# A change to a kernel

A Trainium2 kernel in raw Bass. Each change is traced through the code before it is run; then its result is given, and at the end why.

## The inputs

From the reference program:

~~~python
D_MODEL = 1024
BATCH = 1
SEQ = 512
DEPTH = 1
DEC_BATCH = 8
DEC_SEQ = 8
PAST_LEN = 2048
PAGE_SIZE = 128
SW_HEADS = 8
SW_KV_HEADS = 2
SW_GROUP = SW_HEADS // SW_KV_HEADS
SW_HEAD_DIM = 64
WINDOW = 128
SW_BLOCK = 128
HG_HEADS = 4
HG_KEY_DIM = 128
HG_VAL_DIM = 128
HG_CHUNK = 64
MEM_LEN = 256
MX_HEADS = 4
MX_HEAD_DIM = 128
SW_Q = SW_HEADS * SW_HEAD_DIM
SW_KV = SW_KV_HEADS * SW_HEAD_DIM
HG_K = HG_HEADS * HG_KEY_DIM
HG_V = HG_HEADS * HG_VAL_DIM
MX_W = MX_HEADS * MX_HEAD_DIM
N_BRANCH = 3
IN_SIZES = (SW_Q, SW_KV, SW_KV, HG_K, HG_K, HG_V, HG_V, MX_W, N_BRANCH * D_MODEL)
IN_WIDTH = sum(IN_SIZES)
IN_OFFSETS = tuple(int(o) for o in np.cumsum(IN_SIZES)[:-1])
D_FF = ((8 * D_MODEL + 3 * 256 - 1) // (3 * 256)) * 256
ALPHA = (2.0 * DEPTH) ** 0.25
BETA = (8.0 * DEPTH) ** -0.25
LN_EPS = 1e-5
RMS_EPS = 1e-6
kernel_name = 'hybrid_swa_sink_hgrn2_memory_decode_step'
~~~

The reference program's inputs, by name, type and shape:

~~~text
x_prompt: float32 [1, 512, 1024]
x_sample: float32 [8, 8, 1024]
cache_k_win: float32 [1, 8, 128, 2, 64]
cache_v_win: float32 [1, 8, 128, 2, 64]
state_hgrn: float32 [1, 8, 4, 128, 128]
cache_mem_k: float32 [1, 8, 256, 4, 128]
cache_mem_v: float32 [1, 8, 256, 4, 128]
mem_prompt: float32 [1, 256, 1024]
ln0_w: float32 [1024]
ln0_b: float32 [1024]
w_in: float32 [1, 1024, 6400]
w_up_sw: float32 [1, 512, 1024]
w_up_hg: float32 [1, 512, 1024]
w_up_mx: float32 [1, 512, 1024]
sw_sinks: float32 [1, 8]
hg_lower_bound: float32 [2, 512]
hg_norm_w: float32 [1, 128]
w_mem_kv: float32 [1, 1024, 1024]
w_o: float32 [1, 1024, 1024]
ln1_w: float32 [1, 1024]
ln1_b: float32 [1, 1024]
w_ffn_in: float32 [1, 1024, 5632]
w_ffn_out: float32 [1, 2816, 1024]
ln2_w: float32 [1, 1024]
ln2_b: float32 [1, 1024]
~~~

## The kernel

This version passes the check below. Parts that the changes do not touch are left out, as marked.

~~~python
from contextlib import ExitStack
import numpy as np
import concourse.bass as bass
from concourse import mybir
F32 = mybir.dt.float32
F32R = mybir.dt.float32r
BF16 = mybir.dt.bfloat16
ALU = mybir.AluOpType
ACT = mybir.ActivationFunctionType
AX = mybir.AxisListType
P = 128
D = 1024
KT = D // P
SEQ, NB, NS = 512, 8, 8
T = SEQ + NB * NS
TH = T // 2
WIN, MEM = 128, 256
NBLK = SEQ // P
# ... lines 19 to 27 left out
C_SK, C_SV, C_HQ, C_HF, C_HI, C_HG, C_MQ, C_GATE = 512, 640, 768, 1280, 1792, 2304, 2816, 3328
# ... lines 29 to 68 left out
def weight_units():
    units, outs = [], {}
    def unit(name, k0, nk, c0, nc_):
        units.append((name, k0, nk, c0, nc_))
        return len(units) - 1
    def full(kind, idx, name, c0):
        u = unit(name, 0, KT, c0, P)
        for half in range(2):
            outs[kind, idx, half] = [(u, k, k) for k in range(KT)]
    order = []
    def plan(keys):
        order.extend(keys)
    for idx in range(8):
        u = unit("mem", 0, KT, idx * P, P)
        outs["mem", idx, 0] = [(u, k, k) for k in range(KT)]
        plan([("mem", idx, 0)])
    proj = [("sq", j, None) for j in range(4)] + [("sk", 0, C_SK), ("sv", 0, C_SV)]
    first = {"mq": C_MQ, "hq": C_HQ, "hf": C_HF, "hi": C_HI, "hg": C_HG}
# ... lines 87 to 93 stand in the diff
                full(f"gate{br}", cc, "w_in", C_GATE + GATE_OF[br] * D + cc * P)
                plan([(f"gate{br}", cc, 0), (f"gate{br}", cc, 1)])
            u = unit(f"up{br}", 0, 4, c * P, 2 * P)
            for cc in (c, c + 1):
                for half in range(2):
                    outs[f"up{br}", cc, half] = [(u, 2 * k + cc - c, k) for k in range(4)]
                    plan([(f"up{br}", cc, half)])
    last = None
    for c, half in halves_order(O_TAIL):
        if c != last:
            u, last = unit("w_o", 0, KT, c * P, P), c
        outs["o", c, half] = [(u, k, k) for k in range(KT)]
        plan([("o", c, half)])
    for j in range(FT_):
        for kind, c0 in (("fg", j * P), ("fu", FF + j * P)):
            full(kind, j, "ffn_in", c0)
        plan(ffn_order(j))
    for c, half in halves_order(Y_TAIL):
        if c in Y_PAIRED and half:
            outs["y", c, 1] = parts
            plan([("y", c, 1)])
            continue
        parts = []
        for k0 in range(0, FT_, 8):
            nk = min(8, FT_ - k0)
            u = unit("ffn_out", k0, nk, c * P, P)
            parts += [(u, k, k0 + k) for k in range(nk)]
        outs["y", c, half] = parts
        plan([("y", c, half)])
# ... lines 123 to 129 stand in the diff
        left, extras = [], list(extras)
        for u, _, _ in OUTS[key]:
            if u not in seen:
                seen.add(u)
                if u + 2 < len(UNITS):
                    (left if late == "all" else steps).append(("split_hi", u + 2))
                    (left if late else steps).append(("split_lo", u + 2))
                steps.extend(extras)
                extras = []
        steps.extend(extras)
        number[key] = len(number)
        steps.append(("out",) + key)
        return left
    att = [("ws",)] + [("w", n, g) for n in range(NBLK) for g in range(2)] + [("mp", n) for n in range(NBLK)]
    att += [("ms", 0), ("ms", 1)]
    hg = [None, None]
# ... lines 146 to 153 left out
    turns = []
    def slot(keys):
        s, left = state["pos"], []
        hgrn = state["side"] is hg
        if hgrn:
            if keys and OUTS[keys[0]][0][0] not in seen:
# ... lines 160 to 162 left out
                left = [("split_lo", u + 2)]
# ... lines 164 to 166 left out
        if keys:
            left += out(keys[0], late="lo")
            while turns:
                steps.append(turns.pop(0))
# ... lines 171 to 173 left out
        if not hgrn:
            part("N", s - 1)
        for key in keys[1:]:
            out(key)
        memory_sample = s < len(state["side"]) and state["side"][s] and state["side"][s][0] == "ms"
        for name, i in (("B", s - 1), ("Q", s), ("A", s)) if memory_sample else (("Q", s), ("B", s - 1), ("A", s)):
# ... lines 180 to 213 stand in the diff
            for kind in (f"gate{br}", f"up{br}"):
                for cc in (c, c + 1):
                    if kind[:4] == "gate" and cc == 0:
                        steps += [("branch", br, j) for j in range(4)]
                    if kind == "up2":
                        for half in range(2):
                            out((kind, cc, half))
                            steps.append(("mix", cc, half))
                        continue
                    after = state["pos"] - len(hg) - 2
                    two = (2 * after, 2 * after + 1) if after in (0, 1) else ()
                    steps += [("rms_squares", h) for h in two]
                    slot([(kind, cc, 0), (kind, cc, 1)])
                    steps += [("rms_sum", h) for h in two]
                    if 2 <= after < 6:
                        steps.append(("rms", after - 2))
    pending = []
    def summed():
        while pending:
            steps.append(pending.pop(0))
    def mean(ln, tail, half, c):
        return ("mean", ln, half, c, c == 0, c == (tail if half else KT - 1))
    for c, half in halves_order(O_TAIL):
# ... lines 237 to 244 stand in the diff
    out(first[0])
    steps += [("var", 1, 1), ("norm", 1, 1)]
    late = [out(first[1], late="all"), out(first[2], late="all")]
    out(first[3])
    steps += late[0]
    out(first[4])
    steps += late[1]
    out(first[5])
    for j in range(1, FT_):
# ... lines 254 to 260 stand in the diff
        pending.append(mean(2, Y_TAIL, half, c))
        if (c, half) == (KT - 1, 1):
            summed()
    summed()
    steps += [("center", 2, 1), ("store", 0), ("var", 2, 1), ("store", 1), ("store", 2), ("norm", 2, 1)]
    steps += [("store", i) for i in range(3, 6)]
    return steps, number
SCHEDULE, OUT_NO = schedule()
MAIN_BANKS = 3
# ... lines 270 to 275 stand in the diff
        Y_NO[1 + (_s[1] == "y"), _s[3], _s[2]] = len(Y_NO) + 1
OUT_CHUNKS = [(0, 128), (128, 128), (256, 32), (288, 128), (416, 96), (512, 64)]
def build_decoder_layer(nc, a, outs_):
    ctx = ExitStack()
    with ctx:
        place = {"at": 16512}
        def sb(name, shape, dt, offset=None):
            size = int(np.prod(shape[1:])) * mybir.dt.size(dt)
            if offset is None:
# ... lines 285 to 287 left out
        def sem(name):
            return ctx.enter_context(nc.semaphore(name))
        XH = sb("x_hi", [P, KT, T], F32R)
        XL = sb("x_lo", [P, KT, T], F32R)
        raw0 = place["at"]
        RAW = [sb(f"w_raw{i}", [P, 8, P], F32) for i in range(NRAW)]
        WL = [sb(f"w_lo{i}", [P, 8, P], F32R, raw0 + 4096 * i) for i in range(NRAW)]
        WH = [sb(f"w_hi{i}", [P, 8, P], F32R) for i in range(NHI)]
        IDENT = sb("ident", [P, P], F32)
        ONES = sb("ones", [P, P], F32)
        VEC = sb("vectors", [P, 64], F32)
# ... lines 299 to 308 left out
        EX = [sb(f"exp{i}", [P, TH], F32) for i in range(2)]
        sg0 = place["at"]
        SG = [sb(f"gate{i}", [P, TH], F32) for i in range(4)]
# ... lines 312 to 325 left out
        SQ = sb("sq", [P, 4, T], F32)
# ... lines 327 to 331 left out
        HG = sb("hg", [P, 4, T], F32)
        skv = place["at"]
        SK = sb("sk", [P, T], F32)
        SV = sb("sv", [P, NBLK + 1, P], F32)
# ... lines 336 to 369 left out
        SIN = [sb(f"sample_state{i}", [P, NB, P], F32, o) for i, o in enumerate((mkv, mq0))]
        SOUT = [sb(f"sample_state_new{i}", [P, NB, P], F32, o + 4096) for i, o in enumerate((mkv, mq0))]
        VB = [sb(f"v_by_batch{i}", [64, NB, P], F32, o) for i, o in enumerate((skv, hv0))]
# ... lines 373 to 376 left out
        GL = sb("hidden_lo", [P, FT_, T], F32R, arena + FT_ * T * 4)
        o = arena + 2 * FT_ * T * 4
        Y = sb("pre_norm", [P, KT, T], F32, o); o += KT * T * 4
        SQR = sb("squares", [P, KT, TH], F32, o); o += KT * TH * 4
        OUTT = [sb(f"out_tokens{i}", [P, D], F32, o + 4096 * i) for i in range(2)]
# ... lines 382 to 388 stand in the diff
        ident_in, vec_in, sink_in, attc_in, mask_in = (
            sem(n) for n in ("ident_in", "vec_in", "sink_in", "attc_in", "mask_in"))
        memx_in = [sem(f"memx_in{i}") for i in range(2)]
        xs_in = [sem(f"xs_in{i}") for i in range(5)]
        vecT_ready, setup_done, lb_shifted, lb_exp = (
            sem(n) for n in ("vecT_ready", "setup_done", "lb_shifted", "lb_exp"))
        x_var, x_rstd, x_scaled, xT_ready, x_lo_done = (
            sem(n) for n in ("x_var", "x_rstd", "x_scaled", "xT_ready", "x_lo_done"))
        memT_ready, mem_hi_done, turn_ready = sem("memT_ready"), sem("mem_hi_done"), sem("turn_ready")
        f_ready, logf_done, b_ready = sem("f_ready"), sem("logf_done"), sem("b_ready")
        cache_in, cacheT_ready, sample_q = sem("cache_in"), sem("cacheT_ready"), sem("sample_q")
        ring_in = [sem(f"ring_in{i}") for i in range(4)]
        ring_used, memK_turned, mkb_used, qm_ready = (
            sem(n) for n in ("ring_used", "memK_turned", "mkb_used", "qm_ready"))
        scores_ready, max_ready, p_exp, p_ready, pT_ready, pv_ready = (
            sem(n) for n in ("scores_ready", "max_ready", "p_exp", "p_ready", "pT_ready", "pv_ready"))
        d_ready, e_ready, ekq_ready, a_ready, a_sum, kT_ready, ho_ready = (
            sem(n) for n in ("d_ready", "e_ready", "ekq_ready", "a_ready", "a_sum", "kT_ready", "ho_ready"))
        vb_ready, state_decayed, kv_stored = (sem(n) for n in ("vb_ready", "state_decayed", "kv_stored"))
        state_in, state_out = ([sem(f"{n}{i}") for i in range(2)] for n in ("state_in", "state_out"))
        rms_sq, rms_sum, rms_rstd, branch_split = (
            sem(n) for n in ("rms_sq", "rms_sum", "rms_rstd", "branch_split"))
        mix_split, y_ready, mean_ready, centered, squared, var_ready, ln_rstd = (
# ... lines 412 to 417 stand in the diff
        vec = {n: VEC[:, 8 * i:8 * i + 8] for i, n in
               enumerate(("ln0_w", "ln0_b", "ln1_w", "ln1_b", "ln2_w", "ln2_b", "hg_lb"))}
        NORMW = VEC[:, 56:57]
        att_units = [s[1:] for s in SCHEDULE if s[0] == "A" and s[1] != "h"]
        att_no = {u: i for i, u in enumerate(att_units)}
        n_att = len(att_units)
        hg_units = [s[1:] for s in SCHEDULE if s[0] == "A" and s[1] == "h"]
        hg_no = {u: i for i, u in enumerate(hg_units)}
        first_use, last_use = {}, {}
        for key in ORDER:
            for n, (u, _, _) in enumerate(OUTS[key]):
# ... lines 429 to 432 left out
        def unit_used(eng, u):
            if u in inner_no:
                eng.wait_ge(w_used, inner_no[u])
            else:
                eng.wait_ge(out_ready, OUT_NO[last_use[u][0]] + 1)
        def main_bank(key):
            return OUT_NO[key] % MAIN_BANKS
        def out_saved(eng, key):
            eng.wait_ge(bank_free[main_bank(key)], OUT_NO[key] // MAIN_BANKS + 1)
        bank_use = {}
        def saved(eng, *what):
            bank, count = bank_use[what]
            eng.wait_ge(bank_free[bank], count)
        def moving(key, k):
            kind, _, half = key
            cols = slice(half * TH, half * TH + TH)
# ... lines 449 to 461 left out
        def f32(ap):
            return ap.bitcast(F32)
# ... lines 464 to 478 left out
                return [(raw[:, :, :].rearrange("p (k c) n -> p k (c n)", k=4), w)]
            return [(raw[:, 0:nk, :], w)]
        raw_count, raw_full = [0] * NRAW, {}
        for u in range(len(UNITS)):
            raw_count[u % NRAW] += 16 * len(unit_source(u))
# ... lines 484 to 489 stand in the diff
            return P if u[:2] == ("w", 0) else 0
        def keys_free(eng, b):
            eng.wait_ge(memK_turned, b + 1)
            if b >= 2:
                last = b - 2
                if last % 4 < 3:
                    eng.wait_ge(mkb_used, 3 * (last // 4) + last % 4 + 1)
                else:
                    eng.wait_ge(scores_ready, att_no["ms", last // 4] + 1)
        SILU = ("hq", "hg", "fg")
        gate_used_no = {key: i + 1 for i, key in enumerate(k for k in ORDER if k[0][:2] == "up")}
        def sig_dst(key):
            kind, idx, half = key
            cols = slice(half * TH, half * TH + TH)
# ... lines 504 to 510 left out
        def _(pe):
            uses = [0] * 8
            def take(bank, *what):
                if uses[bank]:
                    pe.wait_ge(bank_free[bank], uses[bank])
                uses[bank] += 1
                if what:
                    bank_use[what] = (bank, uses[bank])
                return BANK[bank]
            def main(key):
# ... lines 521 to 524 left out
                    return
                bank = take(main_bank(key))
                if kind == "mem":
                    saved(pe, "memx", 1, 0)
                    saved(pe, "memx", 1, 1)
                elif kind[:2] == "up":
# ... lines 531 to 538 stand in the diff
                n = MEM if kind == "mem" else TH
# ... lines 540 to 546 stand in the diff
                    pe.matmul(bank[:, 0:n], wl, hi, start=False, stop=False)
                    mm = pe.matmul(bank[:, 0:n], wh, hi, start=False, stop=(i == len(parts) - 1))
                    if last_use[u] == (key, i) and u in inner_no:
                        mm.then_inc(w_used, 1)
                mm.then_inc(out_ready, 1)
            def main_pair(c):
                keys = ("y", c, 0), ("y", c, 1)
                banks = [take(main_bank(key)) for key in keys]
                parts = OUTS[keys[0]]
# ... lines 556 to 562 stand in the diff
                            if u != unit:
                                continue
                            hi, lo = moving(keys[half], k)
                            wh, wl = WH[u % NHI][:, tile, :], WL[u % NRAW][:, tile, :]
                            pe.matmul(bank[:, 0:TH], wh, lo, start=(i == 0), stop=False)
                            pe.matmul(bank[:, 0:TH], wl, hi, start=False, stop=False)
                            mm = pe.matmul(bank[:, 0:TH], wh, hi, start=False, stop=(i == len(parts) - 1))
                            if last_use[u] == (keys[half], i) and u in inner_no:
                                mm.then_inc(w_used, 1)
                        if unit == parts[-1][0]:
                            mm.then_inc(out_ready, 1)
# ... lines 574 to 660 left out
            def values(u):
                kind, no = u[0], att_no[u]
                saved(pe, "pT", no, 0)
                if kind != "ms":
                    saved(pe, "pT", no, 1)
                ptf = PT[:].rearrange("p a c t -> p (a c t)")
                bank = take(V_, "pv", no)
                if kind == "w":
                    n, g = u[1:]
                    c0 = lo_of(u) // P
                    for kv in range(2):
                        for c in range(c0, 2):
                            mm = pe.matmul(bank[64 * kv:64 * kv + 64, 0:256], SV[:, n - 1 + c, 64 * kv:64 * kv + 64],
                                           PT[:, 2 * kv:2 * kv + 2, c, :], start=(c == c0), stop=(c == 1))
                elif kind == "ws":
                    for kv in range(2):
                        for b in range(NB):
                            r, c = b // 2, 2 * (b % 2) + kv
                            dst = bank[64 * kv:64 * kv + 64, 32 * b:32 * b + 32]
                            col = P * r + 32 * c
                            pe.matmul(dst, VC[:, b, 64 * kv:64 * kv + 64], ptf[:, col:col + 32],
                                      start=True, stop=False)
                            mm = pe.matmul(dst, SV[0:64, NBLK, 64 * kv:64 * kv + 64],
                                           ptf[0:64, 512 + col:512 + col + 32], start=False, stop=True)
                elif kind == "mp":
                    for h in range(4):
                        for c in range(2):
                            mm = pe.matmul(bank[:, P * h:P * h + P], MV[:, c, P * h:P * h + P], PT[:, h, c, :],
                                           start=(c == 0), stop=(c == 1))
                else:
                    for bl in range(4):
                        vals = ring_tile()
                        for h in range(4):
                            for c in range(2):
                                col = 32 * h + 8 * bl
                                mm = pe.matmul(bank[:, col:col + 8], vals[:, c, P * h:P * h + P],
                                               ptf[:, P * c + col:P * c + col + 8],
                                               start=(c == 0), stop=(c == 1))
                        if bl < 3:
                            mm.then_inc(ring_used, 1)
                mm.then_inc(pv_ready, 1)
            def hgrn_pairs(u):
                _, n, h = u
                no = hg_no[u]
                t0, w, levels = hg_cols(n)
                cols = slice(t0, t0 + w)
# ... lines 707 to 716 left out
            def hgrn_out(u):
                _, n, h = u
                no = hg_no[u]
                _, w, _ = hg_cols(n)
# ... lines 721 to 745 left out
            for s in SCHEDULE:
# ... lines 747 to 749 left out
                elif what == "setup":
                    pe.wait_ge(vec_in, 128)
                    pe.transpose(take(V_, "vec")[:, 0:57], VR[0:57, :], IDENT[0:57, 0:57]).then_inc(vecT_ready, 1)
# ... lines 753 to 805 left out
                elif what == "C":
                    (hgrn_out if rest[0] == "h" else values)(rest)
                elif what == "rms_sum":
                    h = rest[0]
                    for half in range(2):
                        pe.wait_ge(rms_sq, 2 * h + half + 1)
# ... lines 812 to 832 stand in the diff
                    t0, n = OUT_CHUNKS[i]
                    for j in range(2):
                        pe.wait_ge(ln_hi, 16 + 8 * (i // 3) + 4 * j + 4)
                        bank = take((S0_, T1_)[i % 2] if j else (S1_, V_)[i % 2], "outT", i, j)
                        for k in range(4):
                            mm = pe.transpose(bank[0:n, P * k:P * k + P], Y[:, 4 * j + k, t0:t0 + n], IDENT[:])
                    mm.then_inc(outT_ready, 1)
        @block.sync
        def _(sp):
# ... lines 842 to 844 left out
            for u in range(len(UNITS)):
                if u >= NRAW:
                    unit_used(sp, u - NRAW)
                for dst, src in unit_source(u):
                    sp.dma_start(dst, src).then_inc(raw_in[u % NRAW], 16)
# ... lines 850 to 857 left out
        def _(pool):
# ... lines 859 to 902 left out
            pool.memset(QM[:], 0.0).then_inc(pool_step, 1)
            pool.wait_ge(pool_step, 1)
# ... lines 905 to 912 left out
            def hgrn_distances(u):
                _, n, h = u
# ... lines 915 to 923 left out
                for i, m in enumerate(levels):
                    v = level_view(b, m)
                    pool.tensor_tensor(level_view(e[:, i, 0:w], m), v,
                                      v[:, :, m - 1:m].to_broadcast([P, w // (2 * m), 2 * m]), ALU.subtract)
                c = w if n < NBLK else NS
                v = b.rearrange("p (b m) -> p b m", m=c)
                pool.tensor_tensor(e[:, 7, 0:w].rearrange("p (b m) -> p b m", m=c), v,
                                  v[:, :, c - 1:c].to_broadcast([P, w // c, c]), ALU.subtract).then_inc(d_ready, 1)
            def load_states(h):
# ... lines 933 to 938 stand in the diff
                elif s[:3] == ("N", "h", NBLK):
                    h = s[3]
                    no = hg_no["h", NBLK, h]
                    if h == 0:
                        pool.wait_ge(branch_split, 8)
# ... lines 944 to 946 left out
                    pool.tensor_tensor(VB[h % 2][:, :, :], over(HV[0:NB * NS, NBLK, P * h:P * h + P], NB),
# ... lines 948 to 954 left out
                elif s[:3] == ("C", "h", NBLK):
                    h = s[3]
                    no = hg_no["h", NBLK, h]
                    if h == 0:
                        for hh in range(4):
                            saved(pool, "state", hg_no["h", NBLK - 1, hh])
                        load(prompt_state_out, outs_["state_p"].rearrange("h d e -> d h e"), STATE[:])
                    pool.wait_ge(ho_ready, no + 1)
                    saved(pool, "state", no, 0)
                    saved(pool, "state", no, 1)
# ... lines 965 to 979 stand in the diff
            pool.wait_ge(state_out[0], 32)
            pool.wait_ge(state_out[1], 32)
        @block.scalar
        def _(act):
            steps = [0]
            ex_use = [0, 0]
            n_turn = [0]
            def wait_gate_free(key):
                kind, idx, half = key
                if kind == "fg":
# ... lines 990 to 996 left out
            def step(ins):
                steps[0] += 1
                ins.then_inc(act_step, 1)
                act.wait_ge(act_step, steps[0])
            def copy(dst, src):
                return act.activation(dst, src, ACT.Copy)
            def main(key):
# ... lines 1004 to 1007 left out
                cols = slice(half * TH, half * TH + TH)
                if kind == "mem":
                    act.wait_ge(out_ready, no + 1)
                    dst = MKT[:, idx, :] if idx < 4 else FT[idx % 2][:, 0:MEM]
                    copy(dst, BANK[b][:, 0:MEM]).then_inc(bank_free[b], 1)
                elif kind in ("sq", "mq", "sk", "sv", "hi"):
                    act.wait_ge(out_ready, no + 1)
# ... lines 1015 to 1017 left out
                elif kind == "hf":
                    act.wait_ge(out_ready, no + 1)
# ... lines 1020 to 1022 left out
                    act.activation(EX[half][:], bank, ACT.Exp, scale=-1.0).then_inc(bank_free[b], 1)
                elif kind in SILU or kind[:4] == "gate":
                    act.wait_ge(out_ready, no + 1)
                    if kind == "fg" and idx == 0:
                        act.wait_ge(ln_lo[half], KT)
# ... lines 1028 to 1055 left out
            def save_probs_T(u):
# ... lines 1057 to 1061 left out
                if kind == "ws":
                    copy(ptf[:, 0:512], BANK[T0_][:, :]).then_inc(bank_free[T0_], 1)
                    copy(ptf[0:64, 512:1024], BANK[T1_][0:64, :]).then_inc(bank_free[T1_], 1)
                elif kind == "ms":
                    copy(ptf[:, 0:256], BANK[T0_][:, 0:256]).then_inc(bank_free[T0_], 1)
# ... lines 1067 to 1089 left out
            def hgrn_decays(u):
                _, n, h = u
# ... lines 1092 to 1111 left out
            def save_decayed_keys(u):
# ... lines 1113 to 1115 left out
                copy(KTM[no % 2][0:w, :], BANK[T0_][0:w, 0:P]).then_inc(bank_free[T0_], 1)
            def split(u):
                act.wait_ge(raw_in[u % NRAW], raw_full[u])
                if u >= NHI:
                    unit_used(act, u - NHI)
                n = unit_tiles(u)
                copy(WH[u % NHI][:, 0:n, :], RAW[u % NRAW][:, 0:n, :]).then_inc(w_hi, 1)
            for s in SCHEDULE:
# ... lines 1124 to 1128 left out
                elif what == "setup":
                    act.wait_ge(vecT_ready, 1)
                    copy(VEC[:, 0:57], BANK[V_][:, 0:57]).then_inc(bank_free[V_], 1)
# ... lines 1132 to 1134 left out
                elif what == "memx":
                    t = rest[0]
                    act.wait_ge(memT_ready, t + 1)
                    for i in range(2):
                        copy(MH[:, 4 * i:4 * i + 4, P * t:P * t + P],
                             BANK[T0_ + i][:, :].rearrange("p (k t) -> p k t", k=4)).then_inc(mem_hi_done, 1)
# ... lines 1141 to 1159 left out
                elif what == "turn_mem":
# ... lines 1161 to 1164 left out
                    copy(dst, BANK[V_][:, 0:MEM].rearrange("p (c n) -> p c n", c=2)).then_inc(bank_free[V_], 1)
# ... lines 1166 to 1193 left out
                elif what == "C":
                    if rest[0] == "h":
                        _, n, h = rest
                        t0, w, _ = hg_cols(n)
                        act.wait_ge(ho_ready, hg_no[rest] + 1)
                        copy(HQ[:, h, t0:t0 + w], BANK[V_][:, 0:w]).then_inc(bank_free[V_], 1)
                    else:
                        save_values(rest)
                elif what == "rms_sum":
                    h = rest[0]
                    for half in range(2):
                        act.wait_ge(rms_sum, 2 * h + half + 1)
                        bank = (V_, T1_)[half]
                        copy(RRS[:, 2 * h + half, :], BANK[bank][:, 0:TH]).then_inc(bank_free[bank], 1)
# ... lines 1208 to 1217 left out
                elif what == "center":
                    ln, half = rest
                    if ln > 1 or half:
                        act.wait_ge(var_ready, 2 * (ln - 1) + half)
                    for c in range(KT):
                        if c < KT - 1:
                            act.wait_ge(centered, 14 * (ln - 1) + 7 * half + c + 1)
                        else:
                            saved(act, "mean", ln, half)
                        act.activation(SQR[:, c, :], Y[:, c, half * TH:half * TH + TH], ACT.Square)\
                            .then_inc(squared, 1)
                elif what == "var":
                    ln, half = rest
                    act.wait_ge(var_ready, 2 * (ln - 1) + half + 1)
# ... lines 1232 to 1235 left out
                elif what == "norm":
                    ln, half = rest
                    cols = slice(half * TH, half * TH + TH)
                    for c in range(KT):
                        act.wait_ge(ln_scaled, 16 * (ln - 1) + 8 * half + c + 1)
                        dst = XH[:, c, cols] if ln == 1 else Y[:, c, cols]
                        act.activation(dst, Y[:, c, cols], ACT.Identity, bias=vec[f"ln{ln}_b"][:, c:c + 1])\
                            .then_inc(ln_hi, 1)
                elif what == "store":
# ... lines 1245 to 1250 left out
                    copy(OUTT[no % 2][0:n, 0:512], BANK[bank][0:n, :]).then_inc(bank_free[bank], 1)
        @block.vector
        def _(dve):
            steps = [0]
            ex_use = [0, 0]
            n_silu = [0]
            def step(ins):
                steps[0] += 1
                ins.then_inc(dve_step, 1)
                dve.wait_ge(dve_step, steps[0])
            def main(key):
# ... lines 1262 to 1264 left out
                cols = slice(half * TH, half * TH + TH)
                if kind == "hf":
# ... lines 1267 to 1269 left out
                    dve.reciprocal(dst, EX[half][:]).then_inc(ex_free[half], 1)
# ... lines 1271 to 1274 left out
                    dve.tensor_scalar(HK[:, idx, cols], dst, -1.0, 1.0, ALU.mult, ALU.add).then_inc(f_ready, 1)
# ... lines 1276 to 1284 left out
                elif kind[:2] == "up":
                    dve.wait_ge(out_ready, OUT_NO[key] + 1)
                    gate = SG[2 * (idx % 2) + half][:]
# ... lines 1288 to 1295 left out
                    else:
                        dve.tensor_tensor(mix, mix, gate, ALU.add).then_inc(gate_used, 1)
                elif kind == "fu":
                    dve.wait_ge(out_ready, OUT_NO[key] + 1)
                    gate = SG[2 * (idx % 2) + half][:]
                    out_saved(dve, ("fg", idx, half))
                    dve.scalar_tensor_tensor(out=gate, in0=gate, scalar=0.5, in1=bank, op0=ALU.mult, op1=ALU.mult)\
                        .then_inc(bank_free[b], 1)
                    out_saved(dve, key)
                    step(dve.tensor_copy(GH[:, idx, cols], gate))
                    dve.tensor_tensor(GL[:, idx, cols], gate, f32(GH[:, idx, cols]), ALU.subtract)\
                        .then_inc(hidden_done, 1)
                elif kind in ("o", "y"):
                    dve.wait_ge(out_ready, OUT_NO[key] + 1)
                    if key == ("o", 0, 0):
                        dve.wait_ge(prompt_state_out, 16)
                    y = Y[:, idx, cols]
                    dve.scalar_tensor_tensor(out=y, in0=f32(XH[:, idx, cols]), scalar=ALPHA, in1=bank,
                                             op0=ALU.mult, op1=ALU.add).then_inc(bank_free[b], 1)
# ... lines 1315 to 1320 stand in the diff
                x = XP[:, no % 2]
                if kind == "ms":
                    for bl in range(4):
                        keys_free(dve, 4 * u[1] + bl)
                        dve.tensor_copy(MKB[bl % 2][:, 2:4, :].rearrange("p h t -> p (h t)"), BANK[T1_][:, :])\
                            .then_inc(bank_free[T1_], 1)
# ... lines 1327 to 1329 left out
                if kind[0] == "w":
                    lo, w = lo_of(u), {"ws": 192}.get(kind, 256)
# ... lines 1332 to 1377 left out
            def hgrn_decayed(u):
                _, n, h = u
# ... lines 1380 to 1400 left out
            def hgrn_mask(u):
                _, n, h = u
                no = hg_no[u]
                _, w, levels = hg_cols(n)
# ... lines 1405 to 1423 left out
            def hgrn_state(u):
                _, n, h = u
                no = hg_no[u]
                dve.wait_ge(ho_ready, no + 1)
                if n == 0:
                    dve.tensor_copy(STATE[:, h, :], BANK[T1_][:, 0:P]).then_inc(bank_free[T1_], 1)
                elif n < NBLK:
                    dve.scalar_tensor_tensor(out=STATE[:, h, :], in0=STATE[:, h, :], scalar=EBL[:, no % 4, 0:1],
                                             in1=BANK[T1_][:, 0:P], op0=ALU.mult, op1=ALU.add)\
                        .then_inc(bank_free[T1_], 1)
                else:
                    dve.wait_ge(state_decayed, h + 1)
                    for i in range(2):
# ... lines 1437 to 1453 stand in the diff
                    dve.memset(EPS[:, 1:2], RMS_EPS)
                    dve.memset(BNV[:], 1.0)
                    step(dve.memset(RST[:], 1.0))
                    dve.memset(RST[:, 0:SEQ:P], 0.0)
                    step(dve.memset(RST[:, SEQ:T:NS], 0.0))
                elif what == "setup":
                    dve.wait_ge(sink_in, 16)
                    step(dve.tensor_scalar(SINK[:], SINK[:], 8.0, None, ALU.mult))
                    saved(dve, "vec")
                    lb = vec["hg_lb"]
                    step(dve.tensor_tensor(LBT[:, 8:12], lb[:, 0:4], lb[:, 4:8], ALU.max))
                    dve.tensor_tensor(LBT[:, 0:4], lb[:, 0:4], LBT[:, 8:12], ALU.subtract)
                    dve.tensor_tensor(LBT[:, 4:8], lb[:, 4:8], LBT[:, 8:12], ALU.subtract).then_inc(lb_shifted, 1)
# ... lines 1467 to 1471 left out
                elif what == "memx":
                    t = rest[0]
                    for i in range(2):
                        dve.wait_ge(mem_hi_done, 2 * t + i + 1)
                        sl = (slice(None), slice(4 * i, 4 * i + 4), slice(P * t, P * t + P))
                        dve.tensor_tensor(ML[sl], BANK[T0_ + i][:, :].rearrange("p (k t) -> p k t", k=4),
                                          f32(MH[sl]), ALU.subtract).then_inc(bank_free[T0_ + i], 1)
# ... lines 1479 to 1488 left out
                elif what == "scale0":
# ... lines 1490 to 1492 left out
                    dve.tensor_scalar(x, x, BNV[0:TOKENS[t][1], t, 0:1], BNR[0:TOKENS[t][1], t:t + 1],
                                      ALU.subtract, ALU.mult).then_inc(x_scaled, 1)
                elif what == "ln0":
# ... lines 1496 to 1508 left out
                    dve.tensor_tensor(XL[:, :, t0:t0 + n], XT[t % 2][:, :, 0:n], f32(XH[:, :, t0:t0 + n]),
                                      ALU.subtract).then_inc(x_lo_done, 1)
# ... lines 1511 to 1545 left out
                elif what == "branch":
                    br, j = rest
                    if j == 0:
                        if br == 0:
                            saved(dve, "pv", n_att - 1)
                        else:
                            dve.wait_ge(out_ready, OUT_NO[f"up{br - 1}", KT - 1, 1] + 1)
# ... lines 1553 to 1556 left out
                elif what == "mix":
                    c, half = rest
                    cols = slice(half * TH, half * TH + TH)
# ... lines 1560 to 1567 left out
                elif what == "center":
                    ln, half = rest
                    mb = MEAN_BANK[half]
                    dve.wait_ge(mean_ready, 2 * (ln - 1) + half + 1)
                    for c in range(KT):
                        y = Y[:, c, half * TH:half * TH + TH]
                        dve.tensor_tensor(y, y, BANK[mb][:, 0:TH], ALU.subtract)\
                            .then_inc(centered if c < KT - 1 else bank_free[mb], 1)
                elif what == "norm":
                    ln, half = rest
                    cols = slice(half * TH, half * TH + TH)
                    dve.wait_ge(ln_rstd, 2 * (ln - 1) + half + 1)
                    saved(dve, "mean", ln, half)
                    for c in range(KT):
                        y = Y[:, c, cols]
# ... lines 1583 to 1594 stand in the diff
                    dve.wait_ge(outT_ready, no + 1)
                    if no >= 2:
                        dve.wait_ge(out_dma[no % 2], 16 * (no // 2))
                    bank = bank_use["outT", no, 1][0]
                    dve.tensor_copy(OUTT[no % 2][0:n, 512:1024], BANK[bank][0:n, :]).then_inc(bank_free[bank], 1)
def kernel(x_prompt, x_sample, cache_k_win, cache_v_win, state_hgrn, cache_mem_k, cache_mem_v, mem_prompt,
           ln0_w, ln0_b, w_in, w_up_sw, w_up_hg, w_up_mx, sw_sinks, hg_lower_bound, hg_norm_w, w_mem_kv,
           w_o, ln1_w, ln1_b, w_ffn_in, w_ffn_out, ln2_w, ln2_b):
# ... lines 1603 to 1648 left out
~~~

## The check

Each version is built for the chip and then run in the instruction-level simulator with its race detector on. The run must end, and the outputs must be finite and agree with the reference within bounds. A version can fail by a data race, a semaphore race, a deadlock, NaN or inf, wrong values, a read of memory that it has not written, or a refusal by the build. The simulator fills memory that was never written with NaN and refuses most reads of bytes that still belong to an earlier tile.

## Change 1, to the kernel above

~~~diff
--- before.py
+++ after.py
@@ -87,7 +87,8 @@
     proj += [(kind, h, first[kind] + h * P) for kind, h in HEAD_TILES]
     for kind, idx, c0 in proj:
         full(kind, idx, "sq" if kind == "sq" else "w_in", idx if kind == "sq" else c0)
-        plan([(kind, idx, 0), (kind, idx, 1)])
+    plan([("sq", 0, 0), ("sq", 1, 0), ("sq", 0, 1), ("sq", 1, 1)])
+    plan([(kind, idx, half) for kind, idx, _ in proj[2:] for half in range(2)])
     for br in range(3):
         for c in range(0, KT, 2):
             for cc in (c, c + 1):
@@ -123,7 +124,8 @@
     return units, outs, order
 UNITS, OUTS, ORDER = weight_units()
 def schedule():
-    steps = [("init",), ("split_hi", 0), ("split_lo", 0), ("split_hi", 1), ("split_lo", 1)]
+    steps = [("init",), ("memx", 0), ("x_load",), ("memx", 1)]
+    steps += [("split_hi", 0), ("split_lo", 0), ("split_hi", 1), ("split_lo", 1)]
     seen = set()
     number = {}
     def out(key, late=None, extras=()):
@@ -180,34 +182,35 @@
             part(name, i)
         steps.extend(left)
         state["pos"] += 1
-    steps += [("memx", 0), ("x_load",), ("memx", 1)]
     for idx in range(8):
         out(("mem", idx, 0))
         if idx:
             steps.append(("turn_mem", idx - 1))
         steps += {1: [("stat", 0), ("stat", 1)], 2: [("stat", 2), ("setup",)], 3: [("stat", 3), ("stat", 4)],
-                  4: [("rstd0",), ("scale0", 0), ("scale0", 1)], 5: [("ln0", 0), ("scale0", 2)],
-                  6: [("ln0", 1), ("scale0", 3)], 7: [("ln0", 2), ("scale0", 4)]}.get(idx, [])
+                  4: [("rstd0",)] + [("scale0", t) for t in range(NBLK + 1)], 5: [("ln0", 0)],
+                  6: [("ln0", 1)], 7: [("ln0", 2)]}.get(idx, [])
     steps += [("turn_mem", 7), ("ln0", 3)]
-    first = True
-    for kind, n in (("sq", 4), ("sk", 1), ("sv", 1)):
-        for j in range(n):
-            out((kind, j, 0))
-            if first:
-                steps.append(("ln0", 4))
-                first = False
-            while turns:
-                steps.append(turns.pop(0))
-            out((kind, j, 1))
-            if kind in ("sk", "sv"):
-                turns.append(("turn", kind, j))
+    out(("sq", 0, 0))
+    steps.append(("ln0", 4))
+    left = out(("sq", 1, 0), late="all")
+    out(("sq", 0, 1))
+    steps += left
+    out(("sq", 1, 1))
+    for kind, j in (("sq", 2), ("sq", 3), ("sk", 0), ("sv", 0)):
+        out((kind, j, 0))
+        while turns:
+            steps.append(turns.pop(0))
+        out((kind, j, 1))
+        if kind in ("sk", "sv"):
+            turns.append(("turn", kind, j))
     steps.append(("wk",))
     state["side"], state["pos"] = att, 0
     for kind, j in HEAD_TILES:
         slot([(kind, j, 0), (kind, j, 1)])
         if kind == "hi":
             turns.append(("turn", kind, j))
-    steps += [("scan", i) for i in range(4)]
+        if (kind, j) == ("hg", 2):
+            steps += [("scan", i) for i in range(4)]
     state["side"], state["pos"] = hg, 0
     for br in range(3):
         for c in range(0, KT, 2):
@@ -237,8 +240,8 @@
         out(("o", c, half))
         summed()
         pending.append(mean(1, O_TAIL, half, c))
-        steps += {(KT - 1, 1): [("center", 1, 0)], (KT - 2, 1): [("var", 1, 0)],
-                  (KT - 3, 1): [("norm", 1, 0)]}.get((c, half), [])
+        steps += {(KT - 1, 1): [("center", 1, 0), ("fold", 1)], (KT - 3, 1): [("var", 1, 0)],
+                  (KT - 4, 1): [("norm", 1, 0)], (KT - 5, 1): [("norm_lo", 0)], (KT - 6, 1): [("norm_lo", 1)]}.get((c, half), [])
     summed()
     steps.append(("center", 1, 1))
     first = ffn_order(0)
@@ -254,7 +257,7 @@
         for key in ffn_order(j):
             out(key)
     for c, half in halves_order(Y_TAIL):
-        extras = {(KT - 2, 1): [("center", 2, 0)], (KT - 3, 1): [("var", 2, 0), ("norm", 2, 0)]}
+        extras = {(KT - 2, 1): [("center", 2, 0), ("fold", 2)], (KT - 3, 1): [("var", 2, 0), ("norm", 2, 0)]}
         out(("y", c, half), extras=extras.get((c, half), ()))
         if not (c in Y_PAIRED and half):
             summed()
@@ -270,6 +273,10 @@
 NRAW, NHI = 4, 3
 S0_, S1_, T0_, T1_, V_ = 3, 4, 5, 6, 7
 MEAN_BANK = (V_, T1_)
+SUM_NO = {}
+for _s in SCHEDULE:
+    if _s[0] == "mean" and not _s[-1] and _s[-2] is False:
+        SUM_NO[_s[1], _s[2]] = max(SUM_NO.values(), default=0) + 1
 Y_NO = {}
 for _s in SCHEDULE:
     if _s[0] == "out" and _s[1] in ("o", "y"):
@@ -382,7 +389,7 @@
         assert o + 8192 <= 229368
         BANK = [ctx.enter_context(nc.psum_tensor(f"bank{i}", [P, 512], F32)) for i in range(8)]
         raw_in = [sem(f"raw_in{i}") for i in range(NRAW)]
-        w_hi, w_lo, w_used, out_ready = sem("w_hi"), sem("w_lo"), sem("w_used"), sem("out_ready")
+        w_hi, w_lo, w_lo_pool, w_used, out_ready = sem("w_hi"), sem("w_lo"), sem("w_lo_pool"), sem("w_used"), sem("out_ready")
         bank_free = [sem(f"bank_free{i}") for i in range(8)]
         dve_step, act_step, pool_step = sem("dve_step"), sem("act_step"), sem("pool_step")
         silu_tanh, gate_used, ex_free = sem("silu_tanh"), sem("gate_used"), [sem(f"ex_free{i}") for i in range(2)]
@@ -412,6 +419,7 @@
             sem(n) for n in ("mix_split", "y_ready", "mean_ready", "centered", "squared", "var_ready", "ln_rstd"))
         hidden_done, ln_scaled, ln_hi, outT_ready = (
             sem(n) for n in ("hidden_done", "ln_scaled", "ln_hi", "outT_ready"))
+        tiles_summed, folded = sem("tiles_summed"), sem("folded")
         ln_lo = [sem(f"ln_lo{i}") for i in range(2)]
         out_dma = [sem(f"out_dma{i}") for i in range(2)]
         cache_moved, prompt_state_out = sem("cache_moved"), sem("prompt_state_out")
@@ -484,6 +492,18 @@
             raw_full[u] = raw_count[u % NRAW]
         def unit_tiles(u):
             return UNITS[u][2] * UNITS[u][4] // P
+        POOL_UNITS = [OUTS[f"gate{br}", c, 0][0][0] for br in range(2) for c in range(KT)]
+        VECTOR_UNITS = [u for u in range(len(UNITS)) if u not in POOL_UNITS]
+        def split_lo(eng, u):
+            eng.wait_ge(w_hi, u + 1)
+            n = unit_tiles(u)
+            eng.tensor_tensor(WL[u % NRAW][:, 0:n, :], RAW[u % NRAW][:, 0:n, :], f32(WH[u % NHI][:, 0:n, :]),
+                              ALU.subtract).then_inc(w_lo_pool if u in POOL_UNITS else w_lo, 1)
+        def lo_split(eng, u):
+            if u in POOL_UNITS:
+                eng.wait_ge(w_lo_pool, POOL_UNITS.index(u) + 1)
+            else:
+                eng.wait_ge(w_lo, VECTOR_UNITS.index(u) + 1)
         def hg_cols(n):
             return (P * n, P, LEVELS) if n < NBLK else (SEQ, NB * NS, SAMPLE_LEVELS)
         def lo_of(u):
@@ -531,8 +551,6 @@
                     pe.wait_ge(branch_split, 4 * int(kind[2]) + 4)
                 elif kind == "o":
                     pe.wait_ge(mix_split, 2 * KT - 1 + half)
-                elif kind[0] == "f":
-                    pe.wait_ge(ln_lo[half], KT)
                 else:
                     pe.wait_ge(x_lo_done, 5 if half else 3)
                 parts = OUTS[key]
@@ -540,7 +558,9 @@
                 for i, (u, tile, k) in enumerate(parts):
                     if first_use[u] == (key, i):
                         pe.wait_ge(w_hi, u + 1)
-                        pe.wait_ge(w_lo, u + 1)
+                        lo_split(pe, u)
+                    if kind == "fg" and idx == 0:
+                        pe.wait_ge(ln_lo[half], k + 1)
                     hi, lo = moving(key, k)
                     wh, wl = WH[u % NHI][:, tile, :], WL[u % NRAW][:, tile, :]
                     pe.matmul(bank[:, 0:n], wh, lo, start=(i == 0), stop=False)
@@ -556,7 +576,7 @@
                 pe.wait_ge(hidden_done, 2 * FT_)
                 for unit in dict.fromkeys(u for u, _, _ in parts):
                     pe.wait_ge(w_hi, unit + 1)
-                    pe.wait_ge(w_lo, unit + 1)
+                    lo_split(pe, unit)
                     for half in range(2):
                         bank = banks[half]
                         for i, (u, tile, k) in enumerate(parts):
@@ -812,21 +832,24 @@
                         bank = take((V_, T1_)[half], "rms", h, half)
                         pe.matmul(bank[:, 0:TH], ONES[:], RSQ[:, 2 * (h % 2) + half, :], start=True,
                                   stop=True).then_inc(rms_sum, 1)
-                elif what == "mean":
-                    ln, half, c, first, last = rest
+                elif what == "mean" and rest[-1]:
+                    ln, half, c, _, _ = rest
+                    bank = take(MEAN_BANK[half], "mean", ln, half)
+                    pe.wait_ge(tiles_summed, SUM_NO[ln, half])
+                    pe.matmul(bank[:, 0:TH], ONES[:], EX[half][:], start=True, stop=False)
                     pe.wait_ge(y_ready, Y_NO[ln, half, c])
-                    mb = MEAN_BANK[half]
-                    bank = take(mb, "mean", ln, half) if first else BANK[mb]
-                    mm = pe.matmul(bank[:, 0:TH], ONES[:], Y[:, c, half * TH:half * TH + TH],
-                                   start=first, stop=last)
-                    if last:
-                        mm.then_inc(mean_ready, 1)
+                    pe.matmul(bank[:, 0:TH], ONES[:], Y[:, c, half * TH:half * TH + TH], start=False, stop=True)\
+                        .then_inc(mean_ready, 1)
                 elif what == "var":
                     ln, half = rest
                     bank = take(T0_, "var", ln, half)
-                    for c in range(KT):
-                        pe.wait_ge(squared, 16 * (ln - 1) + 8 * half + c + 1)
-                        mm = pe.matmul(bank[:, 0:TH], ONES[:], SQR[:, c, :], start=(c == 0), stop=(c == KT - 1))
+                    if half == 0:
+                        pe.wait_ge(folded, ln)
+                        mm = pe.matmul(bank[:, 0:TH], ONES[:], SQR[:, 0, :], start=True, stop=True)
+                    else:
+                        for c in range(KT):
+                            pe.wait_ge(squared, 16 * (ln - 1) + 8 + c + 1)
+                            mm = pe.matmul(bank[:, 0:TH], ONES[:], SQR[:, c, :], start=(c == 0), stop=(c == KT - 1))
                     mm.then_inc(var_ready, 1)
                 elif what == "store":
                     i = rest[0]
@@ -933,6 +956,7 @@
                 load(state_in[h % 2], SIN[h % 2][:], a["state_in"][:, h].rearrange("b d e -> d b e"))
             pool.wait_ge(pv_ready, n_att)
             load_states(0)
+            n_sums, last_sum = 0, [0, 0]
             for s in SCHEDULE:
                 if s[0] == "D" and s[1] == "h":
                     hgrn_distances(s[1:])
@@ -965,15 +989,28 @@
                     load(state_out[h % 2], outs_["state_s"][:, h].rearrange("b d e -> d b e"), SOUT[h % 2][:])
                     if h < 2:
                         load_states(h + 2)
-                elif s == ("norm", 1, 0):
-                    cols = slice(0, TH)
-                    for c in range(KT):
-                        pool.wait_ge(ln_hi, c + 1)
-                        y = Y[:, c, cols]
-                        pool.tensor_scalar(y, y, vec["ln1_b"][:, c:c + 1], None, ALU.add).then_inc(pool_step, 1)
-                        pool.wait_ge(pool_step, c + 2)
-                        pool.tensor_tensor(XL[:, c, cols], y, f32(XH[:, c, cols]), ALU.subtract)\
-                            .then_inc(ln_lo[0], 1)
+                elif s[0] == "split_lo" and s[1] in POOL_UNITS:
+                    split_lo(pool, s[1])
+                elif s[0] == "mean" and not s[4] and not s[5]:
+                    _, ln, half, c, _, _ = s
+                    pool.wait_ge(y_ready, Y_NO[ln, half, c])
+                    if c > 1:
+                        pool.wait_ge(tiles_summed, last_sum[half])
+                    elif ln == 2:
+                        pool.wait_ge(mean_ready, half + 1)
+                    cols = slice(half * TH, half * TH + TH)
+                    pool.tensor_tensor(EX[half][:], Y[:, 0, cols] if c == 1 else EX[half][:], Y[:, c, cols], ALU.add)\
+                        .then_inc(tiles_summed, 1)
+                    n_sums += 1
+                    last_sum[half] = n_sums
+                elif s[0] == "fold":
+                    ln = s[1]
+                    pool.wait_ge(squared, 16 * (ln - 1) + KT)
+                    for i, n in enumerate((4, 2, 1)):
+                        if i:
+                            pool.wait_ge(pool_step, 2 * ln + i - 2)
+                        pool.tensor_tensor(SQR[:, 0:n, :], SQR[:, 0:n, :], SQR[:, n:2 * n, :], ALU.add)\
+                            .then_inc(pool_step if n > 1 else folded, 1)
             pool.wait_ge(cache_moved, 32)
             pool.wait_ge(kv_stored, 96)
             pool.wait_ge(prompt_state_out, 16)
@@ -1315,6 +1352,12 @@
                     out_saved(dve, key)
                     dve.scalar_tensor_tensor(out=y, in0=f32(XL[:, idx, cols]), scalar=ALPHA, in1=y,
                                              op0=ALU.mult, op1=ALU.add).then_inc(y_ready, 1)
+            def norm_lo(half, c):
+                cols = slice(half * TH, half * TH + TH)
+                dve.wait_ge(ln_hi, KT * half + c + 1)
+                dve.scalar_tensor_tensor(out=XL[:, c, cols], in0=Y[:, c, cols], scalar=vec["ln1_b"][:, c:c + 1],
+                                         in1=f32(XH[:, c, cols]), op0=ALU.add, op1=ALU.subtract)\
+                    .then_inc(ln_lo[half], 1)
             def softmax_max(u):
                 kind, no = u[0], att_no[u]
                 st = ST[:, no % 2]
@@ -1437,17 +1480,12 @@
                         o = SOUT[h % 2][:, 4 * i:4 * i + 4, :]
                         dve.tensor_tensor(o, o, BANK[T0_ + i][:, :].rearrange("p (b e) -> p b e", b=4), ALU.add)\
                             .then_inc(bank_free[T0_ + i], 1)
-            def split(u):
-                dve.wait_ge(w_hi, u + 1)
-                n = unit_tiles(u)
-                dve.tensor_tensor(WL[u % NRAW][:, 0:n, :], RAW[u % NRAW][:, 0:n, :], f32(WH[u % NHI][:, 0:n, :]),
-                                  ALU.subtract).then_inc(w_lo, 1)
             for s in SCHEDULE:
                 what, rest = s[0], s[1:]
                 if what == "out":
                     main(rest)
-                elif what == "split_lo":
-                    split(rest[0])
+                elif what == "split_lo" and rest[0] in VECTOR_UNITS:
+                    split_lo(dve, rest[0])
                 elif what == "init":
                     dve.memset(ONES[:], 1.0 / D)
                     dve.memset(EPS[:, 0:1], LN_EPS)
@@ -1583,12 +1621,14 @@
                         dve.scalar_tensor_tensor(out=y, in0=y, scalar=vec[f"ln{ln}_w"][:, c:c + 1],
                                                  in1=SG[half][:], op0=ALU.mult, op1=ALU.mult)\
                             .then_inc(ln_scaled, 1)
+                        if (ln, half) == (1, 1) and c >= 2:
+                            norm_lo(1, c - 2)
                     if (ln, half) == (1, 1):
-                        for c in range(KT):
-                            dve.wait_ge(ln_hi, KT + c + 1)
-                            dve.scalar_tensor_tensor(out=XL[:, c, cols], in0=Y[:, c, cols],
-                                                     scalar=vec["ln1_b"][:, c:c + 1], in1=f32(XH[:, c, cols]),
-                                                     op0=ALU.add, op1=ALU.subtract).then_inc(ln_lo[1], 1)
+                        norm_lo(1, KT - 2)
+                        norm_lo(1, KT - 1)
+                elif what == "norm_lo":
+                    for c in range(4 * rest[0], 4 * rest[0] + 4):
+                        norm_lo(0, c)
                 elif what == "store":
                     no = rest[0]
                     n = OUT_CHUNKS[no][1]
~~~

### Trace

1. Hunks in order.
- weight_units: after the mem keys, ORDER has sq(0,0), sq(1,0), sq(0,1), sq(1,1).
- schedule head: memx and x_load move before the first splits.
- mem loop: all scale0 at idx 4; sq outs reordered with late="all"; scans after ("hg",2).
- o loop: new steps fold 1, norm_lo 0/1; var and norm one tile later.
- y loop: fold 2 after center(2,0).
- SUM_NO table; semaphores w_lo_pool, tiles_summed, folded.
- split_lo/lo_split: gate0 and gate1 units go to GpSimd (WL, RAW, WH).
- PE main: the `kind[0] == "f"` wait on ln_lo becomes per k for fg idx 0; lo_split in main and main_pair.
- PE mean: two matmuls, EX[half] then the last Y tile; PE var half 0: one matmul on SQR[:,0].
- Pool: norm block removed; split, sums into EX, fold on SQR using pool_step.
- DVE: norm_lo (XL, ln_lo, ln_hi); split removed; interleaving in norm(1,1).

2. pool_step count. The printed setup has `pool.memset(QM[:], 0.0).then_inc(pool_step, 1)` and `pool.wait_ge(pool_step, 1)`, so the value is 1 after setup. The removed loop confirms this base: at c=0 it incremented once and waited for `c + 2` = 2. That loop added 8 and is gone. No other printed line increments pool_step, so it stands at 1 when fold 1 begins.

3. Fold, ln=1. The wait is `pool.wait_ge(pool_step, 2 * ln + i - 2)`.
- i=0, n=4: after `squared >= 8`, SQR[0:4] += SQR[4:8]; on completion pool_step becomes 2.
- i=1, n=2: the wait is 2+1-2 = 1. It is already met by the QM memset. The instruction reads SQR[0:2] and SQR[2:4] and writes SQR[0:2], all written by i=0.
- i=2, n=1: the wait is 2+2-2 = 2, met by completion of i=0. It reads SQR[0] and SQR[1], which i=1 writes; i=1 raises the value to 3.
Does any wait cover the producer just before? The values needed are 2 and 3; the values asked are 1 and 2. Each wait is one short.

4. Fold, ln=2. pool_step is 3 after fold 1. i=0 raises it to 4; i=1 waits 4+1-2 = 3, already met. i=1 raises it to 5; i=2 waits 4. The same shortfall holds. The formula fits a base of 0, and the constant `c + 2` of the passing code gives a base of 1. The disagreement resolves in favour of base 1.

5. Does Pool program order close the gap? The Trainium skill, "GPSIMD Engine Reference", states that completion of a Pool instruction gates only what waits on its semaphore and does not hold back the next Pool instruction. It also states that an instruction counts as complete only when its written data has landed in SBUF. Its measured stale read concerns partitions written by another core; here each core reads its own partitions, and for that case it gives no ordering of write before read. The removed code put a pool_step wait between two such same-partition instructions, and the new sum chain does so with tiles_summed. Nothing orders the write of SQR[0:4] by i=0 before the read by i=1: a read-after-write race on SQR at fold 1.

6. SUM_NO. A mean step is ("mean", ln, half, c, first, last); the filter keeps steps that are neither first nor last. Each such step sets SUM_NO[ln, half] to the maximum plus 1, and the maximum is always the latest value, so it equals the running count n_sums of Pool. With c=0 first in a half, six sums run per half. `pe.wait_ge(tiles_summed, SUM_NO[ln, half])` names the last one. Increments all come from Pool. The counts agree.

7. Sum order. At c==1 the sum starts from Y[:,0] and Y[:,1]; `y_ready >= Y_NO[ln, half, 1]` follows tile 0 on the DVE queue. For c>1 it waits `last_sum[half]` and adds into EX. This needs half 1 to visit c=0, then c=1, before any other middle tile. The keys (KT-1,1), (KT-3,1), (KT-4,1) carry center, var, norm, which suggests a descending tail after an ascending start. halves_order and O_TAIL are left out, so the order cannot be run.

8. EX reuse. Earlier users include the hf Exp on ACT and the reciprocal on DVE. The first sum waits y_ready from DVE, after the o outputs and so after those reads. For ln=2, `pool.wait_ge(mean_ready, half + 1)` orders the overwrite after PE read EX for ln=1, since the increment sits on the later matmul and matmuls complete in order, as the Trainium skill's "PSUM — Partial Sum Buffer" states. Closed by that wait.

9. SQR across engines. Fold waits squared 8 (ln=1) and 16+8 = 24 (ln=2), the ends of center(ln,0). PE var half 0 waits `folded >= ln`. ACT center(ln,1) overwrites SQR after `var_ready >= 2*(ln-1)+1`, which follows the fold. ACT center(2,0) waits var_ready 2. These edges hold. Fold 2 sits in extras after center(2,0), and the last half-0 sum precedes it on Pool because the half-0 mean is needed for that center; no cycle appears.

10. Weight split. POOL_UNITS has 16 gate units, in unit order for gate0 then gate1; up units lie between and stay in VECTOR_UNITS. The index +1 equals the increment count per engine when splits are issued in rising u. With late="all" for sq(1,0): unit 9 is seen, and split 11 is delayed until after out(sq,0,1). WH[11 % 3] = WH[8 % 3] and unit 8 is last used by (sq,0,1); `unit_used(act, u - NHI)` then waits for an out already issued. Pool operands are SBUF only. WL is float32r written by Pool; the removed block wrote float32r XL from Pool, the same output type.

11. ln_lo. norm_lo(0,c) waits ln_hi c+1 and increments ln_lo[0] to 8 over two steps; norm_lo(1,c) waits 8+c+1, for c = 0..5 in the loop and 6, 7 after. ACT's ln_hi for c-2 needs ln_scaled of c-2, issued earlier: no cycle. PE fg(0,half) waits k+1 per tile; later f outs follow on the PE queue provided fg idx 0 comes first in each half, and ffn_order is left out. The f kinds now fall to the x_lo_done wait, long met. The o outputs still running in half 1 read XL columns of half 1, disjoint from norm_lo(0). The arithmetic (Y + b) - XH matches the removed pair.

12. Early steps. memx now precedes split_hi 0 on ACT and split_lo 0 on DVE; memx needs no weights in the printed lines. All five scale0 run before ln0; the x buffers and the scan step are left out.

13. Weighing. The fold waits are one short on every schedule, by printed constants, so the detector should meet an unordered write and read of SQR on Pool at fold 1. The wait for value 1 is met by a single long-completed increment, so the fault shows as a data race rather than a semaphore race. The reordered scale0 and scan steps are possible earlier faults with no printed evidence. The forecast is a data race on SQR.

Verdict before the run: it fails with a data race (chance of passing: 24 in 100).

### Result

The version failed with a data race.

~~~text
RaceCondition: Single-core race (core 0)
READ(squares_155) without proper synchronization with prior op WRITE(squares_155) which is Pool instruction #239, but this READ is only synchronized with Pool instructions through #238.
Prior Instruction I-9817 :  PL TensorTensor wait:S[squared]>=8 out=[dt.float32@squares_155_set:[[2304, 128], [1, 1152]]] in=[dt.float32@squares_155_set:[[2304, 128], [1, 1152]], dt.float32@squares_155_set+1152:[[2304, 128], [1, 1152]]] op=AluOpType.add  update:S[pool_step]++1
Current Instruction I-9819 :  PL TensorTensor wait:S[pool_step]>=1 out=[dt.float32@squares_155_set:[[2304, 128], [1, 576]]] in=[dt.float32@squares_155_set:[[2304, 128], [1, 576]], dt.float32@squares_155_set+576:[[2304, 128], [1, 576]]] op=AluOpType.add  update:S[pool_step]++1
~~~

## Trying a fix

Step 3 found this fault. Current Instruction I-9819 is the n=2 add: its wait pool_step>=1 is met by the QM memset, so prior instruction I-9817, Pool #239, is uncovered. The single wait needs one more count, which also mends the n=1 add and fold 2.

~~~diff
--- before.py
+++ after.py
@@ -1009,5 +1009,5 @@
                     for i, n in enumerate((4, 2, 1)):
                         if i:
-                            pool.wait_ge(pool_step, 2 * ln + i - 2)
+                            pool.wait_ge(pool_step, 2 * ln + i - 1)
                         pool.tensor_tensor(SQR[:, 0:n, :], SQR[:, 0:n, :], SQR[:, n:2 * n, :], ALU.add)\
                             .then_inc(pool_step if n > 1 else folded, 1)
~~~

The waits become 2 and 3 in fold 1, then 4 and 5 in fold 2, each equal to the count that the add just before it produces, so none can block. No memory or increment is added. What remains is a fault hidden after fold 1: the norm_lo order, the per-tile ln_lo waits, or the second use of EX. Their printed edges hold, though ffn_order is left out, so a pass is likely. Chance of passing: 85 in 100.

The patched version passed the check.

The pass confirms the forecast: each fold add after the first now waits for the count that the add before it sets, and the patched version was not run on a chip. The patch cures the fault. Each wait joins two adds of which the later reads what the earlier wrote, so the wait is needed for that read, and no part of the change is given up. The change's other hunks passed together; no run tested one of them alone.

## Why change 1 failed

The rule comes from the check's message: a read must be synchronized with the earlier write, even on one queue. Before the change there was no fold, and the Pool pair was protected by `c + 2`, which counted the memset.

Both adds start at partition 0 over 128 partitions, so each core reads its own writes, and harm on a chip is not settled (not run).

The trace in hindsight. The forecast was right, by the right cause. Steps 2 and 3 decided it and hold. Step 4's shortfall at ln=2 is the same fault; the failing run stopped at fold 1 and never showed it, and the same line removes it. Steps 7, 11 and 12 rested on left-out lines (`halves_order`, `ffn_order`, the x buffers, the scan); the patched version keeps that code and passes, so those doubts close for the simulator.

To carry over. When a change adds or removes increments on a shared step semaphore such as `pool_step`, recount its value from setup onward and check that each wait which protects a read asks for at least the value set by the instruction that wrote the data being read, and for no more than can be reached by then.
